# A change to a kernel

A Trainium2 kernel in raw Bass. Each change is traced through the code before it is run; then its result is given, and at the end why.

## The inputs

From the reference program:

~~~python
D_MODEL = 1024
BATCH = 1
SEQ = 512
DEPTH = 2
MEM_LEN = 256
MIX_W = D_MODEL
GROUP_W = MIX_W // 4
N_FOX_HEADS = 4
N_SB_HEADS = 4
N_MLA_HEADS = 4
N_MEM_HEADS = 4
HEAD_DIM = GROUP_W // 4
MLA_Q_RANK = 256
MLA_KV_RANK = 128
MLA_NOPE = HEAD_DIM
MLA_ROPE = 32
MLA_V = GROUP_W // N_MLA_HEADS
ROPE_THETA = 10000.0
BLOCK_Q = 128
LN_EPS = 1e-5
RMS_EPS = 1e-6
FOX_FORGET_BIAS_INIT = 3.0
DEEPNORM_ALPHA = (2 * DEPTH) ** 0.25
DEEPNORM_BETA = (8 * DEPTH) ** -0.25
SPLIT_SIZES = (GROUP_W, GROUP_W, GROUP_W, N_FOX_HEADS,
               GROUP_W, GROUP_W, GROUP_W,
               MLA_Q_RANK, MLA_KV_RANK, MLA_ROPE,
               GROUP_W,
               MIX_W)
IN_COLS = sum(SPLIT_SIZES)
GRID_W = 64
CTX_LEN = 256
HEAD_DIM_2 = 64
A_Q_HEADS = 8
A_KV_HEADS = 2
A_GROUP = A_Q_HEADS // A_KV_HEADS
A_WINDOW = 128
A_BLOCK = 128
B_HEADS = 4
NA_ROWS = 8
NA_COLS = 16
C_CHANNELS = 256
C_CONV_WIDTH = 31
A_Q_W = A_Q_HEADS * HEAD_DIM_2
A_KV_W = A_KV_HEADS * HEAD_DIM_2
def setup_inputs(seed=0):
    out = dict(first_inputs(seed))
    for name, value in second_inputs(seed + 1).items():
        if name != "x":
            out[name + "_2"] = value
    return out
def setup_inputs(seed=0):
    import zlib
    import numpy as np
    out = dict(_drawn_inputs(seed))
    spreads = {}
    factors = {'mem': 3.756,
     'ln_in_g': 2.74,
     'ln_in_b': 2.899,
     'mem_ln_g': 8.0,
     'mem_ln_b': 8.0,
     'b_forget': 64.0,
     'mla_q_norm_g': 8.0,
     'w_mla_q_up': 2.838,
     'mla_kv_norm_g': 8.0,
     'w_mem_kv': 3.435,
     'ctx_2': 200.0,
     'b_mod_2': 8.0,
     'a_sink_2': 195.213,
     'nat_bias_2': 64.0,
     'conv_b_2': 8.0,
     'conv_ln_g_2': 8.0,
     'conv_ln_b_2': 44.87,
     'c_ctx_2': 4.021}
    for name, (base, spread) in spreads.items():
        noise = np.random.default_rng([zlib.crc32(name.encode()), seed]).standard_normal(out[name].shape)
        drawn = base * np.exp(spread * noise) if base else spread * noise
        out[name] = jnp.asarray(drawn.astype(out[name].dtype))
    for name, factor in factors.items():
        out[name] = (out[name] * factor).astype(out[name].dtype)
    return out
~~~

## The kernel

This version passes the check below. Parts that the changes do not touch are left out, as marked.

~~~python
from contextlib import ExitStack
import numpy as np
import concourse.bass as bass
from concourse import mybir
F32 = mybir.dt.float32
I32 = mybir.dt.int32
U32 = mybir.dt.uint32
ALU = mybir.AluOpType
ACT = mybir.ActivationFunctionType
AX = mybir.AxisListType.X
P = 128
D = 1024
KD = D // P
SEQ = 512
NT = SEQ // P
CTX = 256
NC = CTX // P
# ... lines 18 to 30 left out
KROWS = 96
TAPS = 31
HALO = TAPS // 2
EXPERTS = 16
CAP = 2 * SEQ // EXPERTS
CAP_C = 2 * CTX // EXPERTS
# ... lines 37 to 82 left out
    half = ROPE // 2
# ... lines 84 to 101 left out
def build_program(nc, a, known, banks, sem_names, stop=99):
    counts, marks, places, sems = {}, {}, {}, {}
    frozen = [False]
    with ExitStack() as ctx:
# ... lines 106 to 111 left out
        def done(name, event=None, by=1):
            if not frozen[0]:
                counts[name] = counts.get(name, 0) + by
                marks[(name, event)] = counts[name]
            return sem(name), by
        def at(name, event=None):
            return sem(name), known.get((name, event), 1)
# ... lines 119 to 177 left out
        KC = work[:, 6144:7680].rearrange("p (a n) -> p a n", a=6)
# ... lines 179 to 181 left out
        affT = probs[0:EXPERTS, 0:SEQ + CTX]
        topv = probs[0:EXPERTS, 768:864]
        topf = probs[0:EXPERTS, 864:960]
        topi = sb("topi", [EXPERTS, 96], U32)
# ... lines 186 to 200 left out
        ident = cst(C_IDENT)
# ... lines 202 to 219 left out
        def load_slot(eng, key, src):
            n = len(slot_keys)
            s = n % RING
            if n >= RING and slot_keys[n - RING][0] == "moe_end":
                ml = slot_keys[n - RING][1]
                eng.wait_ge(sem("moe_k"), known.get(("moe_k", (ml, 0, 0, 0)), 1) + 48 * ROUNDS - RING + s)
            elif n >= RING:
                eng.wait_ge(*at(*banks.get(("last", slot_keys[n - RING]), ("job_done", None))))
# ... lines 228 to 230 left out
            eng.dma_start(ring[:, s, :].rearrange("p (k n) -> p k n", k=KD), src).then_inc(sem(f"slot{s}"), 16)
# ... lines 232 to 310 left out
        def mix_out(u):
            (kind, l, part), t, hh = u
            chunk = {"fox": 0, "mla": 4, "mem": 6, "wa": 2 * part, "ca": 2 * part, "nb": 4, "cb": 4}[kind] + hh // 2
            dst = mixcT if kind in ("ca", "cb") else mixT
# ... lines 315 to 323 left out
        def pe_n_job(pe, job, slot_key, lhs, tiles, last=True):
# ... lines 325 to 333 left out
        def pe_scores(pe, u):
# ... lines 335 to 340 left out
            parts = []
            if kind in ("fox", "mla"):
                parts = [(q, kz[0:KROWS, hh, 0:(t + 1) * P], 0), (ident, cst(C_CAUSAL), t * P)]
            elif kind == "mem":
                parts = [(q, kz[0:KROWS, hh, 0:CTX], 0)]
            elif kind in ("ca", "cb"):
                parts = [(q, KC[0:KROWS, part if kind == "ca" else 2 + hh, :], 0)]
            elif kind == "nb":
                o = (7 - 2 * t) * 64
                parts = [(q, kz[0:KROWS, hh, :], 0), (ident, bias_of(hh)[:, o:o + SEQ], 0),
                         (q, KC[0:KROWS, 2 + hh, :], SEQ)]
                pe.wait_ge(*at("bias_ready", (l, hh)))
            else:
                j0, j1 = max(t - 1, 0), min(t + 1, NT - 1)
                w = (j1 - j0 + 1) * P
                parts = [(q, kz[0:KROWS, part, j0 * P:(j1 + 1) * P], 0)]
# ... lines 357 to 448 left out
        def pe_modulation(pe, n):
            for _ in range(n):
# ... lines 451 to 464 left out
                nc.tensor.transpose(ps[:, b, 0:P], modrow[:, :], ident).then_inc(*done("job_done", job))
        def pe_head(pe, st, t):
            kind = st[0]
            pe.wait_ge(*at("tile_ready", (st, t)))
            src = res(t) if kind == "plain" else xt[:, t % 2, :]
            for half in range(2):
                job = ("turn", st, t, half)
                b = open_job(pe, job)
                for c in range(4):
                    o = (4 * half + c) * P
                    mm = nc.tensor.transpose(ps[:, b, c * P:(c + 1) * P], src[:, o:o + P], ident)
                mm.then_inc(*done("job_done", job))
        def pe_route(pe, st, t):
            job = ("route", st, t)
# ... lines 479 to 485 left out
        def pe_affinities(pe, st, t):
            job = ("affT", st, t)
            b = open_job(pe, job)
            pe.wait_ge(*at("aff", (st, t)))
            nc.tensor.transpose(ps[0:EXPERTS, b, 0:P], aff[:, t, :], ident).then_inc(*done("job_done", job))
        def mixer_tiles(l):
            return [NT + t for t in range(NC)] * (l == 0) + list(range(NT))
        def staggered(tiles, steps):
            for i in range(len(tiles) + max(lag for _, lag in steps)):
                for step, lag in steps:
                    if 0 <= i - lag < len(tiles):
                        step(tiles[i - lag])
# ... lines 498 to 506 left out
                    for k in range(KD):
                        mm = nc.tensor.matmul(ps[:, b, c * P:(c + 1) * P], lhs[:, k, tl * P:(tl + 1) * P],
                                              ws[c][:, k, :], start=(k == 0), stop=(k == KD - 1))
                mm.then_inc(*done("job_done", job))
                if last:
                    for s in slots[4 * half:4 * half + 4]:
                        last_use(s, job)
        def pe_gate_rows(pe, l, which):
            for r in range(2 if l == 0 else 1):
                for half in range(2):
# ... lines 517 to 523 stand in the diff
                            mm.then_inc(*done("diag_used", (l, which, r, 4 * half + c)))
                    mm.then_inc(*done("job_done", job))
        diag = sb("diag", [P, 2, P])
        def modrow_diag(c):
            return diag[:, c % 2, :]
        def diag_free(l, which, r, c):
            if c % 4 < 3:
                return at("diag_used", (l, which, r, c))
            return at("job_done", ("grow", l, which, r, c // 4))
        def w1(l, name, c):
            return ("w1", l, name, c)
        def first_block_slots(l):
# ... lines 536 to 547 left out
            out += [(w1(l, "mv", c), w_cols(a["w_mem_kv"], l, 256 + c * P)) for c in range(2)]
# ... lines 549 to 558 left out
        def pe_first_block(pe, l):
# ... lines 560 to 614 left out
            for half in range(2):
                job = ("mv", l, half)
# ... lines 617 to 639 left out
            pe.wait_ge(*emptied(("mv", l, 1)))
# ... lines 641 to 666 left out
        def streams(l, name):
            return (0, 1) if l == 0 or name in ("ak", "av", "bk", "bv") else (0,)
# ... lines 669 to 676 left out
        def pe_second_block(pe, l):
            pe.wait_ge(*emptied(("turn", ("pre", l), NT + NC - 1, 1)))
# ... lines 679 to 723 left out
            pe.wait_ge(*emptied(("bq", l, 1, streams(l, "bq")[-1])))
# ... lines 725 to 728 left out
            pe.wait_ge(*at("conv_out", (l, streams(l, "a")[-1])))
            lastu = ("cb", l, 0) if l == 0 else ("nb", l, 0)
            pe.wait_ge(*emptied(("pv", lastu, (NC if l == 0 else NT) - 1, 1)))
            st = ("mixer", l)
            tiles = list(range(NT + NC)) if l == 0 else list(range(NT))
            job_ring.extend(range(6))
            tiles = mixer_tiles(l)
# ... lines 736 to 746 left out
            rows = CAP + (CAP_C if l == 0 else 0)
            pe.wait_ge(*at("topk", l))
            nc.tensor.transpose(ps[0:rows, b, 0:EXPERTS], topv[:, 0:rows], ident[0:EXPERTS, 0:EXPERTS])
            nc.tensor.transpose(ps[0:rows, b, EXPERTS:2 * EXPERTS], topf[:, 0:rows],
                                ident[0:EXPERTS, 0:EXPERTS]).then_inc(*done("job_done", job))
# ... lines 752 to 755 left out
        def at_round(name, event, i, back=0):
            per = known.get(("per_round", event[0], name), 1)
            return sem(name), i * per + max(known.get((name, event), 1) - back * per, -back * per + 1)
# ... lines 759 to 775 left out
        def pe_experts(pe, l):
            rows = CAP + (CAP_C if l == 0 else 0)
            G, U, GC, UC, Y, YC = 2, 3, 4, 5, 6, 7
            def turn_xs(i, u, event):
                for hb in range(2):
# ... lines 781 to 784 left out
                    mm.then_inc(*done("xs_turned", (l, event, hb)))
# ... lines 786 to 840 left out
        def experts_act(act, l):
            rows = CAP + (CAP_C if l == 0 else 0)
            G, U, GC, UC, Y, YC = 2, 3, 4, 5, 6, 7
            def mod_cols(c, r):
                return (modc[:, l, 32 + c, r:r + 1], modc[:, l, 24 + c, r:r + 1])
            def modulate(i, u, event):
# ... lines 847 to 852 left out
                ins.then_inc(*done("xsT_act", (l, event)))
            act.wait_ge(*at("xs_turned", (l, "first", 0)))
            modulate(0, -1, "first")
            def body(i):
                for u in range(2):
# ... lines 858 to 870 left out
                    for half in range(2):
                        ins = nc.scalar.activation(ye[0:CAP, u, half * 512:(half + 1) * 512],
                                                   ps[64 * half:64 * half + 64, Y, :], ACT.Copy)
                    if l == 0:
                        for q in range(4):
                            ins = nc.scalar.activation(ye[CAP:rows, u, q * 256:(q + 1) * 256],
# ... lines 877 to 881 left out
        def experts_dve(dve, l):
            rows = CAP + (CAP_C if l == 0 else 0)
            G, U, GC, UC, Y, YC = 2, 3, 4, 5, 6, 7
            def modulate(i, u, event):
                for c in range(4, 8):
                    for r in range(2 if l == 0 else 1):
                        o, n = ((0, CAP), (CAP, CAP_C))[r]
                        ins = nc.vector.tensor_scalar(xsT[:, (u + 1) % 2, c, o:o + n],
                                                      ps[:, 1, (c - 4) * 96 + o:(c - 4) * 96 + o + n],
                                                      modc[:, l, 32 + c, r:r + 1], modc[:, l, 24 + c, r:r + 1],
                                                      ALU.mult, ALU.add)
                ins.then_inc(*done("xsT_dve", (l, event)))
            dve.wait_ge(*at("xs_turned", (l, "first", 1)))
            modulate(0, -1, "first")
            def body(i):
                for u in range(2):
                    dve.wait_ge(*at_round("moe_k", (l, u, 1, KD - 1), i))
                    dve.wait_ge(*at_round("gated", (l, u, 0), i))
                    nc.vector.tensor_tensor(hid, sig, ps[:, U, :], ALU.mult).then_inc(*done("hid", (l, u, 0)))
                    if l == 0:
                        dve.wait_ge(*at_round("gated", (l, u, 1), i))
                        nc.vector.tensor_tensor(hidc, sigc, ps[:, UC, 0:256], ALU.mult).then_inc(*done("hid", (l, u, 1)))
                    dve.wait_ge(*at_round("hid_turned", (l, u, 0), i))
                    dst = hidT.rearrange("p (a j) t -> p j a t", a=2)[:, :, :, 0:CAP]
                    src = ps[:, G, :].rearrange("p (j a t) -> p j a t", j=4, a=2)
                    ins = nc.vector.tensor_copy(dst, src)
                    if l == 0:
                        dve.wait_ge(*at_round("hid_turned", (l, u, 1), i))
                        dst = hidT.rearrange("p (a j) t -> p j a t", a=4)[:, :, :, CAP:CAP + CAP_C]
                        src = ps[:, GC, 0:256].rearrange("p (j a t) -> p j a t", j=2, a=4)
                        ins = nc.vector.tensor_copy(dst, src)
# ... lines 913 to 917 left out
                    g = gates[0:rows, e:e + 1] if first_round(i) else gates[0:rows, bass.ds(e, 1)]
                    nc.vector.tensor_scalar(ye[0:rows, u, :], ye[0:rows, u, :], g, None,
                                            ALU.mult).then_inc(*done("ye", (l, u)))
            rounds(dve, l, body)
        def experts_pool(pool, l):
            rows = CAP + (CAP_C if l == 0 else 0)
            src = a["x_norm"][l]
            dst = a["y_moe"][l]
            def gather(event, e, b):
                col_e = idx[0:rows, e:e + 1] if first_round(e) else idx[0:rows, bass.ds(e, 1)]
                nc.gpsimd.tensor_copy(idx_at[b][0:rows, :], col_e).then_inc(*done("idx_at", (l, event)))
            def start(b, w):
# ... lines 930 to 932 left out
                nc.gpsimd.indirect_dma_start(
                    out=xs[0:rows, b, :], out_offset=None, in_=src,
                    in_offset=bass.IndirectOffsetOnAxis(ap=idx_at[b][0:rows, 0:1], axis=0)).then_inc(sem(f"gathered{b}"), 16)
# ... lines 936 to 949 left out
            def body(i):
                for u in range(2):
# ... lines 952 to 962 left out
                    nc.gpsimd.indirect_dma_start(
                        out=dst, out_offset=bass.IndirectOffsetOnAxis(ap=idx_at[u][0:rows, 0:1], axis=0),
                        in_=ye[0:rows, u, :], in_offset=None, compute_op=ALU.add).then_inc(sem("scattered"), 16)
            rounds(pool, l, body)
        def at_last_store(l):
            return sem("x_norm_stored"), known.get(("x_norm_stored_all", l), 16)
        def dve_norm(dve, event, src, dst, rows=None, final=None):
            k = ln_count[0] % 2
            ln_count[0] += 1
            st = col[:, 16 + 12 * k:28 + 12 * k].rearrange("p (c s) -> p c s", c=2)
            mv = col[:, 40 + 2 * k:42 + 2 * k]
            rstd = col[:, 46 + k:47 + k]
            for c in range(2):
                ins = nc.vector.bn_stats(st[:, c, :], src[:, c * 512:(c + 1) * 512])
# ... lines 977 to 992 stand in the diff
        def act_root(act, event, eps):
            k = ln_count_act[0] % 2
            ln_count_act[0] += 1
            act.wait_ge(*at("variance", event))
            nc.scalar.activation(col[:, 44 + k:45 + k], col[:, 41 + 2 * k:42 + 2 * k], ACT.Sqrt,
                                 bias=epsc(eps)).then_inc(*done("deviation", event))
        def epsc(eps):
            return {LN_EPS: col[:, 50:51], LN_EPS_2: col[:, 51:52]}[eps]
        def rows_of(stage):
            return lnrow[:, 0, :], lnrow[:, 1, :]
        def dve_out(dve, st, t):
            kind, l = st
            for half in range(2):
                o = slice(half * 512, half * 512 + 512)
                job = ("out", st, t, half)
                dve.wait_ge(*at("job_done", job))
                src = ps[:, bank_of(job), :]
                if kind == "first":
                    nc.vector.scalar_tensor_tensor(res(t)[:, o], res(t)[:, o], ALPHA, src, ALU.mult,
                                                   ALU.add).then_inc(*done("evac_dve", job))
                else:
                    dve_gated(dve, job, t, o, src, l)
            if t == (0 if kind == "first" else mixer_tiles(l)[0]):
# ... lines 1016 to 1020 left out
        def dve_gated(dve, job, t, o, src, l):
            if job[3] == 1:
                dve.wait_ge(*at("dve_step", ("res", job[1], t, 0)))
            elif t != mixer_tiles(l)[0]:
                dve.wait_ge(*at("dve_step", ("res", job[1], mixer_tiles(l)[mixer_tiles(l).index(t) - 1], 1)))
            r = 1 if ctile(t) else 0
            if t == mixer_tiles(l)[0] and job[3] == 0:
                rr = 1 if l == 0 else 0
                dve.wait_ge(*emptied(("grow", l, 0, rr, 1)))
            nc.vector.tensor_tensor(rot_t[:, :], grow[:, r, o], src, ALU.mult).then_inc(*done("evac_dve", job))
            dve.wait_ge(*at("evac_dve", job))
            nc.vector.scalar_tensor_tensor(res(t)[:, o], res(t)[:, o], ALPHA, rot_t[:, :], ALU.mult,
                                           ALU.add).then_inc(*done("dve_step", ("res", job[1], t, job[3])))
# ... lines 1034 to 1036 left out
        def dve_head(dve, st, t):
# ... lines 1038 to 1041 left out
            if len(seen) >= 2:
                pst, pt = seen[-2]
                dve.wait_ge(*at("job_done", ("turn", pst, pt, 1)))
                if pst[0] == "route":
# ... lines 1046 to 1049 left out
        def act_head(act, st, t, root=True):
# ... lines 1051 to 1053 left out
            for half in range(2):
                job = ("turn", st, t, half)
                act.wait_ge(*at("job_done", job))
                src = ps[:, bank_of(job), :].rearrange("p (c t) -> p c t", c=4)
                tl = t - NT if ctile(t) else t
                ts = slice(tl * P, (tl + 1) * P)
                if kind == "plain" or kind == "memory":
                    dst = hcT if ctile(t) else hT
                    ins = nc.scalar.activation(dst[:, 4 * half:4 * half + 4, ts], src, ACT.Copy)
                else:
                    if half == 0 and (t == 0 or kind == "route" and t == mixer_tiles(l)[0]):
# ... lines 1065 to 1068 left out
                    for c in range(4):
                        cc = 4 * half + c
                        if kind == "pre":
                            dst = (hcT if ctile(t) else hT)[:, cc, ts]
                        else:
                            dst = h2t[:, t % 2, cc, :]
                        ins = nc.scalar.activation(dst, src[:, c, :], ACT.Identity, bias=modc[:, l, o + cc, r:r + 1],
                                                   scale=modc[:, l, o + 8 + cc, r:r + 1])
                ins.then_inc(*done("evac_act", job))
        def act_route(act, st, t):
            job = ("route", st, t)
            act.wait_ge(*at("job_done", job))
            act.wait_ge(*at("route_max", (st, t)))
            nc.scalar.activation(aff[:, t, :], ps[:, bank_of(job), 0:EXPERTS], ACT.Exp, bias=col[:, 10 + t % 2:11 + t % 2],
                                 accum_out=col[:, 12 + t % 2:13 + t % 2]).then_inc(*done("evac_act", job))
        def act_affinities(act, st, t):
            job = ("affT", st, t)
            act.wait_ge(*at("job_done", job))
            nc.scalar.activation(affT[:, t * P:(t + 1) * P], ps[0:EXPERTS, bank_of(job), 0:P],
                                 ACT.Copy).then_inc(*done("evac_act", job))
        def dve_route(dve, st, t):
            job = ("route", st, t)
            dve.wait_ge(*at("job_done", job))
            nc.vector.tensor_reduce(col[:, 10 + t % 2:11 + t % 2], ps[:, bank_of(job), 0:EXPERTS], AX, ALU.max,
                                    negate=True).then_inc(*done("route_max", (st, t)))
            dve.wait_ge(*at("evac_act", job))
            nc.vector.reciprocal(col[:, 14 + t % 2:15 + t % 2],
                                 col[:, 12 + t % 2:13 + t % 2]).then_inc(*done("dve_step", ("rr", st, t)))
# ... lines 1097 to 1118 stand in the diff
            ins.then_inc(*done("topk", l))
            job = ("topT", l)
            rows = CAP + (CAP_C if l == 0 else 0)
            b = bank_of(job)
            dve.wait_ge(*at("job_done", job))
            nc.vector.tensor_copy(gates[0:rows, 0:EXPERTS], ps[0:rows, b, 0:EXPERTS])
            nc.vector.tensor_copy(idxf[0:rows, 0:EXPERTS],
                                  ps[0:rows, b, EXPERTS:2 * EXPERTS]).then_inc(*done("evac_dve", job))
            dve.wait_ge(*at("evac_dve", job))
            nc.vector.tensor_copy(idx[0:rows, 0:EXPERTS], idxf[0:rows, 0:EXPERTS])
            nc.vector.tensor_copy(idx[0:rows, EXPERTS:EXPERTS + 1], idxf[0:rows, 0:1]).then_inc(*done("idx", l))
        def dve_moe_out(dve, l):
            st = ("experts", l)
            tiles = list(range(NT + NC)) if l == 0 else list(range(NT))
            for t in tiles:
# ... lines 1134 to 1139 left out
                nc.vector.tensor_tensor(y, y, grow[:, r, :], ALU.mult).then_inc(*done("dve_step", ("gy", l, t)))
                dve.wait_ge(*at("dve_step", ("gy", l, t)))
                nc.vector.scalar_tensor_tensor(res(t), res(t), ALPHA, y, ALU.mult,
                                               ALU.add).then_inc(*done("dve_step", ("ry", l, t)))
# ... lines 1144 to 1150 left out
        def act_moe_out(act, l):
            st = ("experts", l)
            tiles = list(range(NT + NC)) if l == 0 else list(range(NT))
            for t in tiles:
# ... lines 1155 to 1157 left out
        def dve_softmax(dve, ph, scale_mix):
            us = units_of(ph)
            def top(u):
# ... lines 1161 to 1165 left out
                else:
                    nc.vector.tensor_reduce(rmax(u), s_psum(u), AX, ALU.max).then_inc(*done("dve_step", ("mx", u)))
                    dve.wait_ge(*at("dve_step", ("mx", u)))
                    nc.vector.tensor_scalar(nmax(u), rmax(u), sink_col(u), -1.0, ALU.max,
                                            ALU.mult).then_inc(*done("nmax", u))
            def norm(u):
                dve.wait_ge(*at("probs", u))
                total = rsum(u)
                if has_sink(u):
                    dve.wait_ge(*at("sink_exp", u))
                    nc.vector.tensor_tensor(rmax(u), rsum(u), esink(u), ALU.add).then_inc(*done("dve_step", ("su", u)))
# ... lines 1177 to 1181 left out
                nc.vector.tensor_scalar(p, p, rinv(u), None, ALU.mult).then_inc(*done("probs_normed", u))
            def leave(u):
                job = pair_job(u)
                dve.wait_ge(*at("job_done", job))
                src = ps[:, bank_of(job), 0:P]
                dst = mix_out(u)
                if scale_mix:
                    ins = nc.vector.tensor_tensor(dst, dst, src, ALU.mult)
                else:
                    ins = nc.vector.tensor_copy(dst, src)
# ... lines 1192 to 1200 left out
        def act_softmax(act, ph):
            us = units_of(ph)
            def expo(u):
# ... lines 1204 to 1206 left out
                if w is not None:
# ... lines 1208 to 1212 left out
            def copy(u):
                n = seq[u]
                for c, blocks in enumerate(chunks_of(u)):
# ... lines 1216 to 1229 left out
        def act_heads(act, name, l, c, r, dst, scale=1.0, heads=True):
            job = (name, l, c, r) if r is not None else (name, l, c)
            n = CTX if r == 1 or name == "memk" else SEQ
            act.wait_ge(*at("job_done", job))
            for e in range(2):
                ins = nc.scalar.activation(dst[0:HD, 2 * (c % 2) + e, 0:n], ps[e * HD:(e + 1) * HD, bank_of(job), 0:n],
                                           ACT.Copy, scale=scale)
            ins.then_inc(*done("evac_act", job))
        def act_values(act, job, dst, tiles):
            act.wait_ge(*at("job_done", job))
            nc.scalar.activation(dst, ps[:, bank_of(job), 0:tiles * P].rearrange("p (t n) -> p t n", t=tiles),
                                 ACT.Copy).then_inc(*done("evac_act", job))
        mod_act = iter(mod_order)
        mod_dve = iter(mod_order)
        def act_modulation(act, n):
            for _ in range(n):
# ... lines 1246 to 1248 left out
                nc.scalar.activation(modrow[:, :], ps[:, bank_of(job), 0:P], ACT.Copy).then_inc(*done("evac_act", job))
        def dve_modulation(dve, n):
            for _ in range(n):
                l, j = next(mod_dve)
                job = ("modT", l, j)
                dve.wait_ge(*at("job_done", job))
                src = ps[:, bank_of(job), 0:P].rearrange("p (q x) -> p q x", q=4)
                for r in range(2):
                    o = V_BMOD + 48 * l + 4 * j
                    dst = modc[:, l, 4 * j:4 * j + 4, r]
                    ins = nc.vector.tensor_tensor(dst, src[:, :, r], vec[:, o:o + 4], ALU.add)
                ins.then_inc(*done("evac_dve", job))
                dve.wait_ge(*at("evac_dve", job))
# ... lines 1262 to 1276 stand in the diff
                    job = ("grow", l, which, r, half)
                    act.wait_ge(*at("job_done", job))
                    nc.scalar.activation(grow[:, r, half * 512:(half + 1) * 512], ps[:, bank_of(job), :],
                                         ACT.Copy).then_inc(*done("evac_act", job))
        def act_first_block(act, l):
            for c in range(8):
                job = ("gate", l, c)
                act.wait_ge(*at("job_done", job))
                nc.scalar.activation(mixT[:, c, :], ps[:, bank_of(job), :], ACT.Silu).then_inc(*done("evac_act", job))
# ... lines 1286 to 1290 left out
            nc.scalar.activation(kr[HD:KROWS, :], ps[HD:KROWS, b, :], ACT.Copy).then_inc(*done("evac_act", job))
# ... lines 1292 to 1315 left out
            nc.scalar.activation(ckvT, ps[:, bank_of(job), :], ACT.Copy).then_inc(*done("evac_act", job))
            for c in range(2):
                job = ("cq", l, c)
                act.wait_ge(*at("job_done", job))
                nc.scalar.activation(cqT[:, c, :], ps[:, bank_of(job), :], ACT.Copy).then_inc(*done("evac_act", job))
            for i, (job, r) in enumerate(((("kvsum", l), KVR), (("qsum", l), QR))):
                act.wait_ge(*at("job_done", job))
                nc.scalar.activation(rms[:, i, :], ps[:, bank_of(job), :], ACT.Sqrt, scale=1.0 / r,
                                     bias=col[:, 51:52]).then_inc(*done("evac_act", job))
            for hh in range(HEADS):
                job = ("mk", l, hh)
                act.wait_ge(*at("job_done", job))
                nc.scalar.activation(kz[0:HD, hh, :], ps[0:HD, bank_of(job), :], ACT.Copy).then_inc(*done("evac_act", job))
            for half in range(2):
                job = ("mv", l, half)
                act.wait_ge(*at("job_done", job))
                nc.scalar.activation(v[:, 2 * half:2 * half + 2, :], ps[:, bank_of(job), :].rearrange("p (t n) -> p t n", t=2),
                                     ACT.Copy).then_inc(*done("evac_act", job))
            for hh in range(HEADS):
                job = ("mqu", l, hh)
                act.wait_ge(*at("job_done", job))
                nc.scalar.activation(qz[0:MLA_QK, hh, :], ps[0:MLA_QK, bank_of(job), :], ACT.Copy,
                                     scale=MLA_QK ** -0.5).then_inc(*done("evac_act", job))
# ... lines 1339 to 1344 left out
            for c in range(2):
                act_values(act, ("memv", l, c), v[:, 0:NC, c * P:(c + 1) * P], NC)
# ... lines 1347 to 1354 left out
        def act_stick(act, l):
            def softplus(n):
# ... lines 1357 to 1362 left out
                nc.scalar.activation(t, ps[:, n % 2, 0:w], ACT.Abs).then_inc(*done("act_step", ("s0", l, n)))
                act.wait_ge(*at("act_step", ("s0", l, n)))
# ... lines 1365 to 1380 left out
        def dve_stick(dve, l):
            def softplus(n):
# ... lines 1383 to 1388 left out
                nc.vector.scalar_tensor_tensor(sp[:, hh % 2, o:o + w], ps[:, n % 2, 0:w], 0.0, sbt[:, n % 2, 0:w],
                                               ALU.max, ALU.add).then_inc(*done("softplus_raw", (l, n)))
                dve.wait_ge(*at("softplus_raw", (l, n)))
                nc.vector.tensor_tensor(sp[:, hh % 2, o:o + P], sp[:, hh % 2, o:o + P], cst(C_STRICT),
                                        ALU.mult).then_inc(*done("softplus", (l, n)))
# ... lines 1394 to 1399 left out
            def leave(p):
                job = ("sbpv", l, p)
                dve.wait_ge(*at("job_done", job))
                nc.vector.tensor_tensor(mixT[:, 2 + p, :], mixT[:, 2 + p, :], ps[:, bank_of(job), :],
                                        ALU.mult).then_inc(*done("evac_dve", job))
# ... lines 1405 to 1411 left out
        def dve_first_block(dve, l):
            dve.wait_ge(*at("f_log", l))
            nc.vector.scalar_tensor_tensor(fls[0:HEADS, 0, :], flog[0:HEADS, :], 0.0, fls[0:HEADS, 0, :], ALU.min,
                                           ALU.subtract).then_inc(*done("dve_step", ("lf", l)))
            dve.wait_ge(*at("dve_step", ("lf", l)))
            nc.vector.tensor_tensor_scan(fls[0:HEADS, 1, :], const[0:HEADS, C_ONE:C_ONE + 1].broadcast_to([HEADS, SEQ]), fls[0:HEADS, 0, :], 0.0, ALU.mult,
                                         ALU.subtract).then_inc(*done("fcum", l))
            dve.wait_ge(*at("evac_act", ("gate", l, 7)))
# ... lines 1420 to 1423 left out
            for i, (name, job) in enumerate((("kv", ("kvsum", l)), ("q", ("qsum", l)))):
                dve.wait_ge(*at("evac_act", job))
# ... lines 1426 to 1439 left out
            for name, job, dst in [("k", ("krr", l), kr[R, :])] + [(hh, ("mqr", l, hh), qz[R, hh, :]) for hh in range(HEADS)]:
                dve.wait_ge(*at("job_done", job))
                nc.vector.tensor_tensor(rope_t[R, :], sin, ps[R, bank_of(job), :], ALU.mult).then_inc(*done("evac_dve", job))
                nc.vector.tensor_tensor(dst, dst, cos, ALU.mult).then_inc(*done("dve_step", ("rc", l, name)))
                dve.wait_ge(*at("evac_dve", job))
                dve.wait_ge(*at("dve_step", ("rc", l, name)))
                nc.vector.tensor_tensor(dst, dst, rope_t[R, :], ALU.add).then_inc(
# ... lines 1447 to 1461 left out
        def act_conv_in(act, l):
            act.wait_ge(*at("roped", (l, "ak", 0)))
            for c in range(2):
                job = ("a", l, c, 0)
                act.wait_ge(*at("job_done", job))
                nc.scalar.activation(hp[:, c, HALO:HALO + SEQ], ps[:, bank_of(job), :], ACT.Copy).then_inc(*done("evac_act", job))
            for c in range(2):
# ... lines 1469 to 1472 left out
                nc.scalar.activation(glu, ps[:, bank_of(job), :], ACT.Sigmoid).then_inc(*done("evac_act", job))
        def dve_taps(dve, l, r, n, src, gate_of):
            dve.wait_ge(*at("halo", (l, r)))
            for c in range(2):
                dve.wait_ge(*at("evac_act", ("g", l, c, r)))
                x = src[:, c, HALO:HALO + n]
                nc.vector.tensor_tensor(x, x, gate_of(c), ALU.mult).then_inc(*done("glu", (l, r, c)))
# ... lines 1480 to 1497 left out
        def dve_conv_norm(dve, l, r):
# ... lines 1499 to 1506 left out
            nc.vector.tensor_tensor(csq[:, :, 0:n], acc[:, :, 0:n], acc[:, :, 0:n], ALU.mult).then_inc(*done("conv_sq", (l, r)))
            dve.wait_ge(*at("evac_act", ("cvar", l, r)))
# ... lines 1509 to 1513 left out
        def act_conv_out(act, l, r):
# ... lines 1515 to 1517 left out
            nc.scalar.activation(csd[:, 0:n], ps[:, bank_of(job), 0:n], ACT.Sqrt, scale=1.0 / 256,
                                 bias=col[:, 51:52]).then_inc(*done("evac_act", job))
            act.wait_ge(*at("conv_normed", (l, r)))
            dst = (mixT, mixcT)[r]
            for c in range(2):
                ins = nc.scalar.activation(dst[:, 6 + c, 0:n], acc[:, c, 0:n], ACT.Silu,
# ... lines 1524 to 1526 left out
        def act_rope_in(act, l, name, c):
# ... lines 1528 to 1532 left out
            nc.scalar.activation(rt1, ps[:, bank_of(job), :], ACT.Copy,
                                 scale=HD ** -0.5 if name == "aq" else 1.0).then_inc(*done("evac_act", job))
        def dve_rope(dve, l, name, c):
            job = ("rot", l, name, c)
            dve.wait_ge(*at("job_done", job))
            nc.vector.tensor_tensor(rot_t[:, :], axial[:, SEQ:2 * SEQ], ps[:, bank_of(job), :],
                                    ALU.mult).then_inc(*done("evac_dve", job))
            nc.vector.tensor_tensor(rt1, rt1, axial[:, 0:SEQ], ALU.mult).then_inc(*done("dve_step", ("ro", l, name, c)))
            dve.wait_ge(*at("evac_dve", job))
            dve.wait_ge(*at("dve_step", ("ro", l, name, c)))
            dst = qz if name == "aq" else kz
            for e in range(2):
                R = slice(e * HD, (e + 1) * HD)
                ins = nc.vector.tensor_tensor(dst[0:HD, 2 * (c % 2) + e, :], rt1[R, :], rot_t[R, :], ALU.add)
# ... lines 1547 to 1550 left out
        def act_second_block(act, l):
# ... lines 1552 to 1563 left out
            act_values(act, ("av", l, 0, 1), VC[:, :, 0:P], NC)
            for c in range(2):
                act_ctx_keys(act, l, ("bk", l, c, 1), 2 + 2 * c)
            for c in range(2):
                act_values(act, ("bv", l, c, 1), VC[:, :, P + c * P:P + (c + 1) * P], NC)
            for part in range(2):
# ... lines 1570 to 1572 left out
                if part == 0:
                    for r in streams(l, "a"):
# ... lines 1575 to 1582 left out
            for c in range(2):
                for r in streams(l, "bq"):
# ... lines 1585 to 1590 left out
            tiles = list(range(NT + NC)) if l == 0 else list(range(NT))
            rt = ("route", l)
# ... lines 1593 to 1595 left out
            staggered(mixer_tiles(l), [
# ... lines 1597 to 1603 left out
        def act_conv_in_ctx(act, l):
            for c in range(2):
                job = ("a", l, c, 1)
                act.wait_ge(*at("job_done", job))
                nc.scalar.activation(hpc[:, c, HALO:HALO + CTX], ps[:, bank_of(job), 0:CTX], ACT.Copy).then_inc(*done("evac_act", job))
            for c in range(2):
                job = ("g", l, c, 1)
                act.wait_ge(*at("job_done", job))
                nc.scalar.activation(gluc[:, c, :], ps[:, bank_of(job), 0:CTX], ACT.Sigmoid).then_inc(*done("evac_act", job))
        mixcf = mixcT[:, :, :].rearrange("p a b -> p (a b)")
        hpc = mixcf[:, 0:2 * (CTX + 2 * HALO)].rearrange("p (c n) -> p c n", c=2)
        gluc = mixcf[:, 576:1088].rearrange("p (c n) -> p c n", c=2)
        def act_ctx_keys(act, l, job, first):
            act.wait_ge(*at("job_done", job))
            for e in range(2):
                ins = nc.scalar.activation(KC[0:HD, first + e, :], ps[e * HD:(e + 1) * HD, bank_of(job), 0:CTX], ACT.Copy)
            ins.then_inc(*done("evac_act", job))
        def dve_conv_ctx(dve, l):
            dve.wait_ge(*at("conv_out", (l, 0)))
            dve_taps(dve, l, 1, CTX, hpc, lambda c: gluc[:, c, :])
        def dve_second_block(dve, l):
# ... lines 1625 to 1631 left out
            if l == 0:
                dve_conv_ctx(dve, l)
                dve_conv_norm(dve, l, 1)
            for part in range(2):
                if part == 1:
                    dve_rope(dve, l, "aq", 2)
                    dve_rope(dve, l, "aq", 3)
                dve_softmax(dve, ("wa", l, part), False)
                if l == 0:
                    dve_softmax(dve, ("ca", l, part), False)
# ... lines 1642 to 1648 stand in the diff
                dve_out(dve, st, t)
# ... lines 1650 to 1658 stand in the diff
            sem(name)
        for s in range(RING):
            sem(f"slot{s}")
        block = ctx.enter_context(nc.Block())
        @block.tensor
        def _(pe):
            pe.wait_ge(sem("const_landed"), 32)
            pe.wait_ge(*at("cond", 0))
            for t in (NT, NT + 1):
                pe_head(pe, ("plain", -1), t)
# ... lines 1669 to 1673 left out
            for l in range(DEPTH):
                if stop > 2 + l:
                    for t in (range(NT, NT + NC) if l == 0 else []):
                        pe_head(pe, ("pre", 0), t)
                    if l > 0:
                        for t in range(NT + NC):
# ... lines 1680 to 1682 left out
        def _(act):
# ... lines 1684 to 1699 left out
            for l in range(DEPTH):
                if stop > 2 + l:
                    for t in (range(NT, NT + NC) if l == 0 else []):
# ... lines 1703 to 1705 left out
        def _(dve):
# ... lines 1707 to 1712 left out
            for st, nxt, tiles, rows in ((("mem_ln", 0), ("plain", -1), (NT, NT + 1), grow), (("ln_in", 0), ("plain", 0), range(NT), lnrow)):
                for t in tiles:
# ... lines 1715 to 1717 left out
                    dve_norm(dve, (st, t), res(t), res(t), (rows[:, 0, :], rows[:, 1, :]), final=("tile_ready", (nxt, t)))
# ... lines 1719 to 1721 left out
            for l in range(DEPTH):
                if stop > 2 + l:
                    if l == 0:
                        for t in (NT, NT + 1):
                            dve.wait_ge(sem("ctx_landed"), 16 * NC)
# ... lines 1727 to 1729 left out
        def _(pool):
# ... lines 1731 to 1746 left out
            HR = slice(HD, KROWS)
            for l in range(DEPTH):
                if stop <= l:
                    break
                if l > 0:
                    pool.wait_ge(*at("job_done", ("mv", l - 1, 1)))
                    pool.wait_ge(*at("job_done", ("mqu", l - 1, HEADS - 1)))
                if l == 0:
                    pool.wait_ge(*at("job_done", ("turn", ("plain", -1), NT + NC - 1, 1)))
# ... lines 1756 to 1758 left out
                for k in range(2):
                    kk = slice(4 * k, 4 * k + 4)
# ... lines 1761 to 1777 left out
                pool.wait_ge(*at("evac_act", ("ckv", l, 0)))
                nc.gpsimd.tensor_tensor(sqT[:, 2, :], ckvT, ckvT, ALU.mult).then_inc(*done("squares", (l, 2)))
                for c in range(2):
                    pool.wait_ge(*at("evac_act", ("cq", l, c)))
                    nc.gpsimd.tensor_tensor(sqT[:, c, :], cqT[:, c, :], cqT[:, c, :], ALU.mult).then_inc(*done("squares", (l, c)))
# ... lines 1783 to 1790 left out
            for l in range(DEPTH):
                if stop <= 2 + l:
                    break
                if l == 0:
# ... lines 1795 to 1797 left out
                    for t in range(NC):
                        pool.dma_start(hc[:, t, :], a["ctx_2"][t * P:(t + 1) * P, :]).then_inc(sem("ctx_landed"), 16)
                pool.dma_start(wr[:, :, :], a["w_router_2"][l].rearrange("(k p) e -> p k e", p=P)).then_inc(sem("router_landed"), 16)
                pool.wait_ge(*at("job_done", ("turn", ("pre", l), NT + NC - 1, 1)))
                nc.gpsimd.memset(hp[:, :, 0:HALO], 0.0)
                nc.gpsimd.memset(hp[:, :, HALO + SEQ:SEQ + 2 * HALO], 0.0).then_inc(*done("halo", (l, 0)))
                if l == 0:
                    nc.gpsimd.memset(hpc[:, :, 0:HALO], 0.0)
                    nc.gpsimd.memset(hpc[:, :, HALO + CTX:CTX + 2 * HALO], 0.0).then_inc(*done("halo", (l, 1)))
                pool.wait_ge(*at("halo", (l, streams(l, "a")[-1])))
# ... lines 1808 to 1811 left out
                for hh in range(HEADS):
                    if hh == 0:
                        pool.wait_ge(*at("conv_out", (l, streams(l, "a")[-1])))
# ... lines 1815 to 1820 left out
                    nc.gpsimd.tensor_tensor(rows14, rows14, cst(C_COLMASK, 64).unsqueeze(1).broadcast_to([P, 14, 64]),
                                            ALU.add).then_inc(*done("bias_ready", (l, hh)))
                pool.wait_ge(*at("scores", (("nb", l, 0), NT - 1, HEADS - 1)))
                load_rows(("mixer", l), a["ln1_g_2"][l], a["ln1_b_2"][l])
                tiles = list(range(NT + NC)) if l == 0 else list(range(NT))
                for t in mixer_tiles(l):
                    st = ("route", l)
                    pool.wait_ge(*at("tile_ready", (st, t)))
                    pool.dma_start(a["x_norm"][l][t * P:(t + 1) * P, :], xt[:, t % 2, :]).then_inc(sem("x_norm_stored"), 16)
                    n_stored[0] += 16
# ... lines 1831 to 1836 stand in the diff
                for t in tiles:
                    dst = ysbc[:, t - NT, :] if ctile(t) else ysb[:, t, :]
                    pool.dma_start(dst, a["y_moe"][l][t * P:(t + 1) * P, :]).then_inc(sem("y_landed"), 16)
                    n_y[0] += 16
                for t in tiles:
                    marks[("y_landed", l, t)] = n_y[0]
            if stop > 3:
                for t in range(NT):
                    pool.wait_ge(*at("out_ready", t))
                    pool.dma_start(a["out"][t * P:(t + 1) * P, :], h[:, t, :]).then_inc(sem("out_stored"), 16)
# ... lines 1847 to 1854 left out
        def _(sp_):
# ... lines 1856 to 1877 left out
            for l in range(DEPTH):
# ... lines 1879 to 1888 left out
                def body(i):
                    for u in range(2):
                        e = 2 * i + u
                        for m, w in enumerate((a["w_gate_2"], a["w_up_2"], a["w_down_2"])):
                            for k in range(KD):
# ... lines 1894 to 1899 left out
                                if first_round(i):
                                    src = w[l, e, k * P:(k + 1) * P, :]
                                else:
                                    src = w[l, bass.ds(e, 1), k * P:(k + 1) * P, :].rearrange("o p n -> (o p) n")
                                sp_.dma_start(ring[:, s, :], src).then_inc(sem(f"slot{s}"), 16)
# ... lines 1905 to 1955 left out
~~~

## The check

Each version is built for the chip and then run in the instruction-level simulator with its race detector on. The run must end, and the outputs must be finite and agree with the reference within bounds. A version can fail by a data race, a semaphore race, a deadlock, NaN or inf, wrong values, a read of memory that it has not written, or a refusal by the build. The simulator fills memory that was never written with NaN and refuses most reads of bytes that still belong to an earlier tile.

## Change 1, to the kernel above

~~~diff
--- before.py
+++ after.py
@@ -517,7 +517,7 @@
                     job = ("grow", l, which, r, half)
                     b = open_job(pe, job)
                     for c in range(4):
-                        pe.wait_ge(*at("diag", (l, which, r, 4 * half + c)))
+                        pe.wait_ge(*at(f"diag{which}", (l, which, r, 4 * half + c)))
                         mm = nc.tensor.matmul(ps[:, b, c * P:(c + 1) * P], cst(C_ONE),
                                               modrow_diag(4 * half + c), start=True, stop=True)
                         if c < 3:
@@ -977,16 +977,16 @@
             ins.then_inc(*done("dve_step", ("st", event)))
             dve.wait_ge(*at("dve_step", ("st", event)))
             nc.vector.bn_aggr(mv, col[:, 16 + 12 * k:28 + 12 * k]).then_inc(*done("variance", event))
+            if rows is not None:
+                dve.wait_ge(*at("variance", event))
+                nc.vector.scalar_tensor_tensor(dst, src, mv[:, 0:1], rows[0], ALU.subtract, ALU.mult)
             dve.wait_ge(*at("deviation", event))
             nc.vector.reciprocal(rstd, col[:, 44 + k:45 + k]).then_inc(*done("dve_step", ("ri", event)))
             dve.wait_ge(*at("dve_step", ("ri", event)))
-            ins = nc.vector.tensor_scalar(dst, src, mv[:, 0:1], rstd, ALU.subtract, ALU.mult)
             if rows is not None:
-                ins.then_inc(*done("dve_step", ("n", event)))
-                dve.wait_ge(*at("dve_step", ("n", event)))
-                nc.vector.tensor_tensor(dst, dst, rows[0], ALU.mult).then_inc(*done("dve_step", ("g", event)))
-                dve.wait_ge(*at("dve_step", ("g", event)))
-                ins = nc.vector.tensor_tensor(dst, dst, rows[1], ALU.add)
+                ins = nc.vector.scalar_tensor_tensor(dst, dst, rstd, rows[1], ALU.mult, ALU.add)
+            else:
+                ins = nc.vector.tensor_scalar(dst, src, mv[:, 0:1], rstd, ALU.subtract, ALU.mult)
             ins.then_inc(*done(*(final or ("dve_step", ("b", event)))))
         ln_count = [0]
         ln_count_act = [0]
@@ -1097,22 +1097,22 @@
             dve.wait_ge(*at("dve_step", ("rr", st, t)))
             nc.vector.tensor_scalar(aff[:, t, :], aff[:, t, :], col[:, 14 + t % 2:15 + t % 2], None,
                                     ALU.mult).then_inc(*done("aff", (st, t)))
-        def dve_topk(dve, l):
-            st = ("route", l)
-            tiles = NT + NC if l == 0 else NT
-            dve.wait_ge(*at("evac_act", ("affT", st, mixer_tiles(l)[-1])))
-            parts = [(0, SEQ, 0, CAP)] + ([(SEQ, CTX, CAP, CAP_C)] if l == 0 else [])
-            for r, (o, n, s0, cap) in enumerate(parts):
-                cur = affT[:, o:o + n]
-                for g in range(cap // 8):
-                    s = slice(s0 + 8 * g, s0 + 8 * g + 8)
-                    nc.vector.max(topv[:, s], cur).then_inc(*done("dve_step", ("mx", l, r, g)))
-                    dve.wait_ge(*at("dve_step", ("mx", l, r, g)))
-                    nc.vector.max_index(topi[:, s], topv[:, s], cur).then_inc(*done("dve_step", ("mi", l, r, g)))
+        def dve_topk(dve, l, r):
+            o, n, s0, cap = ((0, SEQ, 0, CAP), (SEQ, CTX, CAP, CAP_C))[r]
+            dve.wait_ge(*at("evac_act", ("affT", ("route", l), (NT, NT + NC)[r] - 1)))
+            cur = affT[:, o:o + n]
+            for g in range(cap // 8):
+                s = slice(s0 + 8 * g, s0 + 8 * g + 8)
+                nc.vector.max(topv[:, s], cur).then_inc(*done("dve_step", ("mx", l, r, g)))
+                dve.wait_ge(*at("dve_step", ("mx", l, r, g)))
+                nc.vector.max_index(topi[:, s], topv[:, s], cur).then_inc(*done("dve_step", ("mi", l, r, g)))
+                if g + 1 < cap // 8:
                     dve.wait_ge(*at("dve_step", ("mi", l, r, g)))
-                    if g + 1 < cap // 8:
-                        nc.vector.match_replace(cur, topv[:, s], cur, -1.0).then_inc(*done("dve_step", ("mr", l, r, g)))
-                        dve.wait_ge(*at("dve_step", ("mr", l, r, g)))
+                    nc.vector.match_replace(cur, topv[:, s], cur, -1.0).then_inc(*done("dve_step", ("mr", l, r, g)))
+                    dve.wait_ge(*at("dve_step", ("mr", l, r, g)))
+        def dve_slots(dve, l):
+            for r in streams(l, "a"):
+                dve.wait_ge(*at("dve_step", ("mi", l, r, (CAP, CAP_C)[r] // 8 - 1)))
             ins = nc.vector.tensor_copy(topf[:, 0:CAP], topi[:, 0:CAP])
             if l == 0:
                 ins = nc.vector.tensor_scalar(topf[:, CAP:CAP + CAP_C], topi[:, CAP:CAP + CAP_C], float(SEQ), None, ALU.add)
@@ -1262,15 +1262,15 @@
                 if j // 2 in (1, 4):
                     nc.vector.tensor_scalar(modc[:, l, 4 * j:4 * j + 4, :], modc[:, l, 4 * j:4 * j + 4, :], 1.0, None,
                                             ALU.add).then_inc(*done("modulation", (l, j)))
-        def dve_gate_rows(dve, l, which):
+        def gate_diagonals(eng, engine, l, which):
             for r in range(2 if l == 0 else 1):
                 for c in range(8):
                     if c >= 2:
-                        dve.wait_ge(*diag_free(l, which, r, c - 2))
+                        eng.wait_ge(*diag_free(l, which, r, c - 2))
                     elif r > 0:
-                        dve.wait_ge(*diag_free(l, which, r - 1, 6 + c))
+                        eng.wait_ge(*diag_free(l, which, r - 1, 6 + c))
                     g = modc[:, l, (16, 40)[which] + c, r:r + 1]
-                    nc.vector.tensor_scalar(modrow_diag(c), ident, g, None, ALU.mult).then_inc(*done("diag", (l, which, r, c)))
+                    engine.tensor_scalar(modrow_diag(c), ident, g, None, ALU.mult).then_inc(*done(f"diag{which}", (l, which, r, c)))
         def act_gate_rows(act, l, which):
             for r in range(2 if l == 0 else 1):
                 for half in range(2):
@@ -1642,7 +1642,7 @@
             dve_softmax(dve, ("nb", l, 0), False)
             if l == 0:
                 dve_softmax(dve, ("cb", l, 0), False)
-            dve_gate_rows(dve, l, 0)
+            gate_diagonals(dve, nc.vector, l, 0)
             st = ("mixer", l)
             tiles = list(range(NT + NC)) if l == 0 else list(range(NT))
             def residual(t):
@@ -1650,9 +1650,10 @@
                 dve_norm(dve, (st, t), res(t), res(t), rows_of(st))
                 dve.wait_ge(*at("dve_step", ("b", (st, t))))
                 dve_head(dve, ("route", l), t)
-            staggered(mixer_tiles(l), [(residual, 0), (lambda t: dve_route(dve, ("route", l), t), 2)])
-            dve_gate_rows(dve, l, 1)
-            dve_topk(dve, l)
+            staggered(mixer_tiles(l), [(residual, 0), (lambda t: dve_route(dve, ("route", l), t), 2),
+                                       (lambda t: t == NT + NC - 1 and dve_topk(dve, l, 1), 4)])
+            dve_topk(dve, l, 0)
+            dve_slots(dve, l)
             experts_dve(dve, l)
             dve_moe_out(dve, l)
         for name in sem_names:
@@ -1831,6 +1832,7 @@
                     marks[("x_norm_stored", st, t)] = n_stored[0]
                     pool.wait_ge(sem("x_norm_stored"), n_stored[0])
                 marks[("x_norm_stored_all", l)] = n_stored[0]
+                gate_diagonals(pool, nc.gpsimd, l, 1)
                 load_rows(("experts", l), a["ln2_g_2"][l], a["ln2_b_2"][l])
                 experts_pool(pool, l)
                 pool.wait_ge(sem("scattered"), known.get(("scatter_base", l), 0) + 16 * EXPERTS)
~~~

### Trace

**Step 1. Hunks in order.**
- `pe_gate_rows`: the PE's wait changes from semaphore `diag` to `diag0` or `diag1`.
- `dve_norm`: with `rows`, one `scalar_tensor_tensor` computes (src − mean)·rows[0] into `dst` before `deviation`. A second computes dst·rstd + rows[1]. The marks `("n", event)` and `("g", event)` go. Without `rows` the instruction is unchanged.
- `dve_topk` is split per stream `r`. The final wait on `mi` moves to the new `dve_slots`. Buffers are `affT`, `topv`, `topi` and `topf`.
- `dve_gate_rows` becomes `gate_diagonals(eng, engine, …)`, writing `diag` and incrementing `diag{which}`.
- `dve_second_block`: which=0 stays on the Vector engine, top-k for r=1 runs at lag 4 inside `staggered`, and r=0 and `dve_slots` follow.
- Pool: `gate_diagonals(pool, nc.gpsimd, l, 1)` runs after the x_norm stores and before `load_rows(("experts", l), …)`.

**Step 2. Values of the norm.** The old form is ((x−m)·rstd)·g + b. The new one is ((x−m)·g), then ·rstd + b, which is equal up to rounding. Operand order fits: `dst, src, mv[:, 0:1], rows[0], ALU.subtract, ALU.mult`, then `dst, dst, rstd, rows[1], ALU.mult, ALU.add`. All operands are SBUF, over the same partitions.

**Step 3. Hazards of the norm.** The first new instruction reads `mv`, and `dve.wait_ge(*at("variance", event))` stands in front of it. It overwrites `src` in place where dst equals src, and both `bn_stats` reads are covered by the wait on `("st", event)`. ACT reads only `col` in `act_root`, so it sees no half-normed row.

Does the second read of `dst` have an order? The first write carries no increment. Behind it on the same queue is the reciprocal, which increments `("ri", event)`, and that is waited on. The Trainium skill's Vector page says the DRAIN after every DVE op does not make a same-engine read-after-write safe, but that a semaphore or one intervening DVE op removes the stale reads it measured; both are here. The wait on the second `bn_stats` covers the first in the same manner.

`rows[0]` is now read before `deviation`. Did that wait also guard the loaded rows? It is an ACT increment of a square root over `col`, unrelated to the row DMA. The row wait must be in the left-out lines, 1016–1020 in `dve_out`, 1134–1139 in `dve_moe_out` or 1715–1717, which precede the whole of `dve_norm`. The printed lines show no guard removed.

**Step 4. Top-k, layer 0.** `mixer_tiles(0)` is [4,5,0,1,2,3]. Tile 5 has index 1, so at lag 4 it fires at i=5, and `range(6+4)` includes that. At i=5 the Vector queue holds residual(3), dve_route(tile 1), then top-k r=1. The function waits `("affT", ("route", 0), 5)`. ACT evacuates tile 4 before tile 5, so columns 512:768 are full.

Trips are CAP_C//8 = 4. At g=0 slice s is 64:72, at g=1 72:80, at g=3 88:96 with no `match_replace`. Stream r=0 has CAP=64, eight trips, s from 0:8 to 56:64, with its wait on tile 3, the last of the list. `match_replace` for r=1 alters only columns 512:768, while ACT may write 0:512 for later tiles. The bytes are disjoint.

For layer 1 the tiles are 0..3, so `t == NT + NC - 1` is never true; `streams(1, "a")` is (0,), so `dve_slots` waits only on ("mi",1,0,7).

**Step 5. Removed final `mi` wait.** Who reads `topi`? `dve_slots` does, after waiting ("mi", 0, 0, 7) and ("mi", 0, 1, 3), both events that exist. PE reads `topv` and `topf` after `topk`, incremented later on the same queue.

**Step 6. Can the early top-k block the loop?** At i=5 DVE waits for ACT's evacuation of tile 5, which needs PE's transpose and `("aff", …, 5)`. That `aff` is produced by dve_route at index 1, i=3, already past. DVE has drained all six residuals by then, so out jobs do not hold PE. ACT could stand before tile 5's affinity only on a route of index 4 or later, whose `route_max` comes at i=6. That needs an ACT affinity lag above 4. The ACT and PE lag lists, 1597–1603 and 736–746, are left out; route at lag 2 on DVE is printed, so an affinity lag above 4 would be unusual. A residual risk remains.

`topv[:, 64:96]` is probs columns 832:864, now written during the mixer. The last softmax pass has `leave(u)` waiting on `job_done`, and PE itself waits on the last `pv` before the mixer. Another view over those columns would sit in left-out lines.

**Step 7. Diagonals on Pool: data inputs.** `modc[:, l, 40 + c, r]` is written by the Vector engine in `dve_modulation`. Pool has waited `tile_ready` of every route tile, incremented by later Vector instructions, and no modulation call lies between the which=0 diagonals and the end of the loop. `ident` lies in the same constants that PE and DVE used before then. `tensor_scalar` here has SBUF fp32 input, output and pointer scalar, and no PSUM, so the GpSimd rule against PSUM is kept.

**Step 8. Diagonals on Pool: the two slots of `diag`.** c=0 and c=1 at r=0 have no wait. The earlier readers are PE's which=0 matmuls for c=6,7. `dve_gated` at the first tile waits `emptied(("grow", l, 0, rr, 1))`, the last which=0 job, before any route `tile_ready`; Pool follows that. At c=2 the wait is `diag_used` of c=0; at c=5 it is `job_done` of half 0, through c=3; at r=1, c=0 and c=1 wait on c=6 and c=7 of r=0. Each Pool write follows its slot's PE read.

**Step 9. `grow` itself.** ACT overwrites `grow` with which=1 after PE's job. Could `dve_gated` still read which=0 rows? Formerly the Vector queue order prevented that. Now the first `diag1` comes after `tile_ready` of the last tile, which follows all gated reads on the Vector queue. The order survives by that chain.

For layer 1, DVE's unwaited c=0,1 writes need layer 0's which=1 job finished. `dve_moe_out` multiplies by `grow`, whose wait is in left-out lines 1134–1139; it must await ACT's copies for its own data.

**Step 10. Semaphores and deadlock.** `diag0` is incremented by DVE alone and `diag1` by Pool alone, so no count mixes engines; keeping one `diag` name would have mixed them. PE alone raises `diag_used` and `job_done`.

Pool enters the diagonals after all stores, and `dve_head` waits only on stores already issued in the loop. Pool then waits on PE's gate matmuls, which formerly preceded `topk`, since DVE could not reach top-k without them. DVE's top-k no longer depends on them. No cycle appears. `sem_names` is made in left-out lines.

**Step 11. Weighing.** No certain fault was met. The riskiest access is Pool's unwaited write to `diag` at c=0,1, closed by `pool.wait_ge(*at("tile_ready", (st, t)))` behind DVE's `emptied(("grow", l, 0, rr, 1))`. The hidden lags of ACT and PE against lag 4 leave a small chance of deadlock, and hidden views of `probs` a small chance of a race. The forecast is a pass.

Verdict before the run: it passes the check (chance of passing: 83 in 100).

### Result

The version passed the check.

## Why change 1 passed

A near version deadlocked:

~~~text
DeadlockException: Deadlock detected!
simulate(): machine quiescent with 57 timeline(s) still parked — deadlock:
  core 0 I-11254: parked on SemWait { wait: SyncWait { sync_type: semaphore, id: 115, ant_name: Some("job_done"), wait_mode: sem_ge_imm, wait_value: Some(360), wait_reg: None }, receive_overhead_ns: 8 }
  core 0 I-15041: parked on SemWait { wait: SyncWait { sync_type: semaphore, id: 115, ant_name: Some("job_done"), wait_mode: sem_ge_imm, wait_value: Some(364), wait_reg: None }, receive_overhead_ns: 7 }
[cut]
~~~

From that version to this one (the hunks that bear on the fault; 2 others are left out):

~~~diff
--- before.py
+++ after.py
@@ -518,5 +518,5 @@
                     b = open_job(pe, job)
                     for c in range(4):
-                        pe.wait_ge(*at("diag", (l, which, r, 4 * half + c)))
+                        pe.wait_ge(*at(f"diag{which}", (l, which, r, 4 * half + c)))
                         mm = nc.tensor.matmul(ps[:, b, c * P:(c + 1) * P], cst(C_ONE),
                                               modrow_diag(4 * half + c), start=True, stop=True)
@@ -1271,5 +1271,5 @@
                         eng.wait_ge(*diag_free(l, which, r - 1, 6 + c))
                     g = modc[:, l, (16, 40)[which] + c, r:r + 1]
-                    engine.tensor_scalar(modrow_diag(c), ident, g, None, ALU.mult).then_inc(*done("diag", (l, which, r, c)))
+                    engine.tensor_scalar(modrow_diag(c), ident, g, None, ALU.mult).then_inc(*done(f"diag{which}", (l, which, r, c)))
         def act_gate_rows(act, l, which):
             for r in range(2 if l == 0 else 1):
~~~

The riskiest point is the move of the second set of gate diagonals to Pool. `done` numbers an event by a running total per name while the engines' programs are built, and Vector's program, both layers, is built before Pool's. The f-string `f"diag{which}"` keeps one incrementing engine per name. `diag1` then runs 1 to 16 in layer 0 and 17 to 24 in layer 1, as Pool raises it.

In the near version both engines raise `diag`. Vector's marks take 16 in layer 0 and 8 in layer 1, so Pool's first mark is 25. In layer 0 the real count is 16, plus two unwaited Pool writes: 18. PE waits for 25, while Pool at c=2 waits for PE's `diag_used`. That cycle follows from the code.

The message names only `job_done`, at 360 and 364. Likely these are ACT waiting for the first gate-row job and Vector for `("topT", l)`: the four gate-row jobs of layer 0 take 360 to 363 and `topT` 364 if PE issues `topT` right after them, an order that is not printed. A stall on the top-k lag would instead hold Vector on `evac_act`. The lag also differs, 3 against 4, in a hunk that is not printed; no run printed separates the two.

On a chip. No chip run of this version is shown, and a pass in the simulator leaves that open.

The trace in hindsight. The forecast was right. Step 10 decided it, with "`diag0` is incremented by DVE alone and `diag1` by Pool alone"; it saw the mixing but did not count it: mark 25 against a real 18.

Step 6: "That needs an ACT affinity lag above 4" is false as a bound from printed code. Index 4's route stands before index 1's affinity when the affinity lag is at least the ACT route lag plus 3 (at exactly plus 3, only if the route step is listed first), and that route lag is not printed; 5 holds only if it is 2.

Steps 3, 6 and 9 leaned on left-out lines: the row wait, the PE and ACT lags, the `grow` wait. The pass settles for this simulated run that lag 4 does not block, and that no race on `probs` was reported.

To carry over. When some increments of a semaphore move to another engine and wait values are totals counted while the programs are built, recount each mark in build order against the count reachable at run time. Give each incrementing engine its own name where the two orders differ.
